# A change to a kernel

A Trainium2 kernel in Tile. Each change is traced through the code before it is run; then its result is given, and at the end why.

## The inputs

From the reference program:

~~~python
D_MODEL = 1024
BATCH = 1
SEQ = 512
DEPTH = 2
GRID_W = 64
CTX_LEN = 256
N_BRANCH = 4
MIX_W = D_MODEL // N_BRANCH
HEAD_DIM = 64
N_HEADS = MIX_W // HEAD_DIM
MLSTM_CHUNK = 128
DECAY_LORA = 32
ICLR_LORA = 32
GATE_LORA = 64
RWKV_GN_EPS = 64e-5
Q_LORA = 192
KV_LORA = 128
QK_NOPE = 64
QK_ROPE = 32
V_HEAD = HEAD_DIM
ROPE_BASE = 10000.0
Q_BLOCK = 128
LRU_C = 8.0
CONV_W = 4
LRU_BLOCKS = N_HEADS
LRU_BS = MIX_W // LRU_BLOCKS
D_FF = 4 * D_MODEL
ALPHA = (2 * DEPTH) ** 0.25
BETA = (8 * DEPTH) ** -0.25
LN_EPS = 1e-5
RMS_EPS = 1e-6
MLSTM_COLS = 4 * MIX_W + 4 * N_HEADS
RWKV_COLS = 3 * MIX_W + 2 * DECAY_LORA + 2 * ICLR_LORA + GATE_LORA
MLA_COLS = Q_LORA + KV_LORA + QK_ROPE
LRU_COLS = MIX_W
IN_WIDTHS = (N_BRANCH * D_MODEL, MLSTM_COLS, RWKV_COLS, MLA_COLS, LRU_COLS)
D_IN = N_BRANCH * D_MODEL + MLSTM_COLS + RWKV_COLS + MLA_COLS + LRU_COLS
kernel_name = 'hybrid_flow_trunk_mlstm_rwkv7_mla_rglru'
~~~

The reference program's inputs, by name, type and shape:

~~~text
x: float32 [1, 512, 1024]
c: float32 [1, 1024]
ctx: float32 [1, 256, 1024]
c_ctx: float32 [1024]
w_mod: float32 [2, 1024, 6144]
b_mod: float32 [2, 6144]
w_in: float32 [2, 1024, 6704]
mlstm_gate_b: float32 [2, 2, 2, 4]
mlstm_norm_g: float32 [2, 256]
rwkv_mu: float32 [2, 960]
rwkv_w0: float32 [2, 2, 256]
rwkv_w2: float32 [2, 2, 32, 256]
rwkv_a0: float32 [2, 2, 256]
rwkv_a2: float32 [2, 2, 32, 256]
rwkv_g2: float32 [2, 64, 256]
rwkv_kk: float32 [2, 256]
rwkv_ka: float32 [2, 256]
rwkv_rk: float32 [2, 4, 64]
rwkv_gn_g: float32 [2, 256]
mla_qn_g: float32 [2, 192]
mla_kvn_g: float32 [2, 128]
mla_wuq: float32 [2, 192, 384]
mla_wuk: float32 [2, 128, 256]
mla_wuv: float32 [2, 128, 256]
lru_conv_w: float32 [2, 4, 256]
lru_conv_b: float32 [2, 256]
lru_wa: float32 [2, 2, 4, 64, 64]
lru_ba: float32 [2, 2, 256]
lru_wx: float32 [2, 2, 4, 64, 64]
lru_bx: float32 [2, 2, 256]
lru_lambda: float32 [2, 2, 256]
w_branch: float32 [2, 4, 256, 1024]
w_out: float32 [2, 1024, 1024]
ln1_g: float32 [2, 1024]
ln1_b: float32 [2, 1024]
w_ff1: float32 [2, 1024, 4096]
w_ff2: float32 [2, 4096, 1024]
ln2_g: float32 [2, 1024]
ln2_b: float32 [2, 1024]
~~~

## The kernel

This version passes the check below. Parts that the changes do not touch are left out, as marked.

~~~python
from contextlib import ExitStack
import numpy as np
import concourse.bass as bass
import concourse.bacc as bacc
import concourse.tile as tile
from concourse import mybir
from concourse.bass_utils import run_bass_kernel_spmd
F32 = mybir.dt.float32
F32R = mybir.dt.float32r
BF16 = mybir.dt.bfloat16
AF = mybir.ActivationFunctionType
ALU = mybir.AluOpType
AX = mybir.AxisListType
PSUM = bass.MemoryType.PSUM
DRAM = bass.MemoryType.DRAM
D = 1024
NCTX = 256
NLAT = 512
T = NCTX + NLAT
DEPTH = 2
# ... lines 21 to 23 left out
VEC = {}
_n = 0
for _name, _w in [
    ("b_mod", 48), ("mu", 8), ("w0", 4), ("a0", 4), ("kk", 2), ("ka", 2), ("rk", 2), ("gn", 2),
# ... lines 28 to 33 left out
SMC = {}
_n = 0
for _name, _w in [("w2a2", 512), ("g2", 256), ("wuq0", 512), ("wuk", 256), ("wuq1", 512), ("wuv", 256)]:
    SMC[_name] = (_n, _w)
    _n += _w
NSM = _n
CST = {}
# ... lines 41 to 47 stand in the diff
NCST = _n
IP = dict(r0=32, k0=33, v0=34, r1=35, k1=36, v1=37, wdad=38, cqgd=39, lru0=40, lru1=41, cq0=42, ckv=43, mix2=44,
          mq0=45, mk0=46, mv0=47, mo0=48, mq1=49, mk1=50, mv1=51, mo1=52)
NIP = 53
def _inproj_columns():
    g = 4 * D
    ml = g
    rw = ml + 4 * MIX + 16
# ... lines 56 to 61 left out
    for i in range(2):
# ... lines 63 to 66 left out
        cols[IP[f"mq{i}"]] = r128(ml + i * 128)
        cols[IP[f"mk{i}"]] = r128(ml + 256 + i * 128)
        cols[IP[f"mv{i}"]] = r128(ml + 512 + i * 128)
        cols[IP[f"mo{i}"]] = r128(ml + 768 + i * 128)
# ... lines 71 to 80 left out
def _constants():
    c = np.zeros((128, NCST), np.float32)
    put = lambda n, a: c.__setitem__((slice(0, a.shape[0]), slice(CST[n][0], CST[n][0] + a.shape[1])), a)
    i = np.arange(128)
    put("ident", np.eye(128, dtype=np.float32))
    put("bones", (i[:, None] // 64 == i[None, :] // 64).astype(np.float32))
    put("ones", np.ones((128, 128), np.float32))
# ... lines 88 to 91 left out
    put("msc", np.concatenate([m0, m1], 1).astype(np.float32))
    tt, ss = i[:, None] % 64, np.arange(64)[None, :]
    put("mut", np.concatenate([ss < tt, ss > tt], 1).astype(np.float32))
    lev = []
    for l in range(6):
        b = 1 << l
        m = ((tt // b) ^ (ss // b)) == 1
        lev.append(np.where(m, -1.0 if l == 0 else 1.0, 0.0))
    put("lev", np.concatenate(lev, 1).astype(np.float32))
    put("id2", (tt == ss).astype(np.float32))
    rope = np.zeros((128, 769), np.float32)
    rope[0:64] = (np.arange(769) % 128 != 0).astype(np.float32)[None]
    q = 8
    inv = (1.0 / (np.float32(10000.0) ** (np.arange(q, dtype=np.float32) / np.float32(q)))).astype(np.float32)
    row = np.repeat(np.arange(NLAT // 64, dtype=np.float32), 64)
    col = np.tile(np.arange(64, dtype=np.float32), NLAT // 64)
    ar = (row[:, None] * inv).astype(np.float32)
    ac = (col[:, None] * inv).astype(np.float32)
# ... lines 110 to 115 stand in the diff
    put("selmod", sel)
    return c
def _kblocks(w):
    k, n = w.shape
    return w.reshape(k // 128, 128, n // 128, 128).transpose(2, 1, 0, 3)
def _layout(inp):
    g = {k: np.asarray(v) for k, v in inp.items()}
# ... lines 123 to 128 left out
    win = np.zeros((DEPTH, NIP, 128, 8, 128), np.float32)
    for i in range(NIP):
        ix = np.array(cols[i])
        w = g["w_in"][:, :, np.maximum(ix, 0)]
        w = np.where(ix >= 0, w, np.float32(0.0)) if (ix < 0).any() else w
# ... lines 134 to 139 left out
    vec = np.zeros((DEPTH, 128, NVEC), np.float32)
    def pv(name, arr):
# ... lines 142 to 166 left out
    sm = np.zeros((DEPTH, 128, NSM), np.float32)
# ... lines 168 to 180 left out
    sm[:, :, o:o + 512] = wuq[:, 0:128]
    o = SMC["wuq1"][0]
    sm[:, 0:64, o:o + 512] = wuq[:, 128:192]
    o = SMC["wuk"][0]
    sm[:, :, o:o + 256] = g["mla_wuk"]
    o = SMC["wuv"][0]
    sm[:, :, o:o + 256] = g["mla_wuv"]
    lruw = np.zeros((DEPTH, 128, 1024), np.float32)
# ... lines 189 to 191 left out
                c0 = ((t * 2 + d) * 2 + gi) * 128
                lruw[:, 0:64, c0:c0 + 64] = g[nm][:, d, 2 * t]
                lruw[:, 64:128, c0 + 64:c0 + 128] = g[nm][:, d, 2 * t + 1]
    a["lruw"] = lruw
    a["sm"] = sm
    a["cst"] = _constants()
    i = np.arange(128)
# ... lines 199 to 207 stand in the diff
        self.tc, self.nc, self.ins, self.out = tc, tc.nc, ins, out
        self.dbg = dbg or {}
        self.depth = depth
        self.stop = stop
    def dump(self, name, ap):
        if name in self.dbg:
            self.nc.sync.dma_start(self.dbg[name], ap)
    def c(self, name, rows=slice(0, 128), a=0, b=None):
        o, w = CST[name]
        return self.cst[rows, o + a:o + (w if b is None else b)]
    def v(self, name, i=0, rows=slice(0, 128)):
        o = VEC[name][0] + i
        return self.vec[rows, o:o + 1]
    def dv(self, name, i=0, rows=slice(0, 128)):
        o = self.dvo[name] + i
        return self.dvec[rows, o:o + 1]
    def bias(self, val):
        i = self.bidx[val]
        return self.cbias[:, i:i + 1]
    def f(self, nm, shape=(128, T), dt=F32):
        return self.sp.tile(list(shape), dt, tag="f", name=nm, bufs=NF)
    def k(self, nm, shape=(128, T), dt=F32):
        return self.sp.tile(list(shape), dt, tag="k", name=nm, bufs=NK)
    def sbt(self, nm, shape, tag=None, bufs=1, dt=F32):
        return self.sp.tile(list(shape), dt, tag=tag or nm, name=nm, bufs=bufs)
    def fp(self, nm):
        return self.pp.tile([128, 512], F32, tag="fp", name=nm, bufs=2)
    def kp(self, nm):
        return self.pp.tile([128, 512], F32, tag="kp", name=nm, bufs=2)
# ... lines 237 to 266 left out
        if key is not None and key in self.wcache:
            return self.wcache[key]
        raw = self.wp.tile([128, 1024], F32, tag="wraw", bufs=2, name="wraw")
        nc.sync.dma_start(raw, src)
        hi = self.wp.tile([128, 1024], F32R, tag="whi", bufs=2, name="whi")
# ... lines 272 to 278 left out
    def ps_full(self):
        return self.pp.tile([128, 1024], F32, tag="m2", name="m2", bufs=2 if self.full else 1), 256
    def ps_one(self, a0, wide=False):
# ... lines 282 to 289 left out
    def ps_for(self, rngs, wide=False):
        return self.ps_full() if len(rngs) == 2 else self.ps_one(rngs[0][0], wide)
# ... lines 292 to 294 left out
    def tick(self):
        t, self.pe = self.pe + 1.0, 0.0
        return t
    def mm3(self, ps, off, w, ks, act, aks, rngs):
        nc = self.nc
        (whi, wlo), (ahi, alo) = w, act
# ... lines 301 to 307 left out
    def mmf(self, ps, lhsT, rhs_fn, rngs, off, start=True, stop=True):
        self.pe += sum(b - a for a, b in rngs) * 0.00168
        for a, b in rngs:
            self.nc.tensor.matmul(ps[:, a + off:b + off], lhsT=lhsT, rhs=rhs_fn(a, b), start=start, stop=stop)
# ... lines 312 to 314 left out
        ps, off = self.ps_for(self.ranges(full))
# ... lines 316 to 322 left out
        nc.scalar.activation(th, ccs, AF.Tanh, scale=0.5)
# ... lines 324 to 332 left out
    def mod_block(self, l, blk):
        nc = self.nc
        ps = self.fp("pmod")
# ... lines 336 to 344 left out
        pq = self.fp("pq")
# ... lines 346 to 352 left out
    def layer(self, l):
        nc, tc = self.nc, self.tc
        self.l = l
        full = self.full = l < DEPTH - 1
        with ExitStack() as ctx:
            self.pp = ctx.enter_context(tc.tile_pool(name=f"psum{l}", bufs=1, space=PSUM, reuse_waits="tile"))
# ... lines 359 to 379 left out
        for _ in range(min(n, len(self.todo))):
            self.mod_block(*self.todo.pop(0))
    def derived(self):
# ... lines 383 to 391 left out
        V = lambda nm: self.vec[:, VEC[nm][0]:VEC[nm][0] + VEC[nm][1]]
# ... lines 393 to 412 left out
    def norm_scales(self, which):
# ... lines 414 to 422 left out
        V = lambda nm: self.vec[:, VEC[nm][0]:VEC[nm][0] + 8].unsqueeze(2).to_broadcast([128, 8, 2])
# ... lines 424 to 446 left out
        self.cqgd = self.k("cqgd")
        if self.l == 0:
            self.identb = self.cp.tile([128, 128], BF16, name="identb")
            nc.vector.tensor_copy(self.identb, self.c("ident"))
# ... lines 451 to 455 left out
        self.smr = self.k("smr")
# ... lines 457 to 459 left out
        time = [0.0, 0.0]
        live = [True, True]
# ... lines 462 to 478 left out
    def gates(self, n, first):
        nc = self.nc
        full = self.full
        q0 = 0 if full else 256
        R = self.ranges(full)
# ... lines 484 to 490 left out
            raw = self.wp.tile([128, 256], F32, tag="wbraw", bufs=2, name="wbraw")
            nc.sync.dma_start(raw, self.ins["wbr"][self.l, n, dt])
            hi = self.wp.tile([128, 256], F32R, tag="wbhi", bufs=2, name="wbhi")
# ... lines 494 to 508 left out
    def merge_last(self):
        nc = self.nc
        q0 = 0 if self.full else 256
        self.zs = ([], [])
        for dt, _ in enumerate(self.gates(1, False)):
# ... lines 514 to 522 left out
    def post(self, l):
        nc = self.nc
        full = self.full
        q0 = 0 if full else 256
# ... lines 527 to 537 left out
        def proj(srcs, act, which, last):
# ... lines 539 to 542 left out
            for gi, (rng, col) in enumerate(groups if last else [(None, None)]):
# ... lines 544 to 547 left out
                for n, et in enumerate(ets):
                    w = self.load_w(*srcs(et))
                    rr = [rng] if last else allr
                    ps, off = self.ps_for(rr, True)
                    self.mm3(ps, off, w, range(8), act, range(8), rr)
                    for (a, b), j in ([(rng, col)] if last else ([(LAT, 0), (CTX, 1)] if full else [(LAT, 0)])):
                        nc.vector.scalar_tensor_tensor(x[et][:, a:b], ps[:, a + off:b + off], gm[:, et, j:j + 1],
                                                       x[et][:, a:b], op0=ALU.mult, op1=ALU.add)
                    if last:
# ... lines 557 to 561 left out
                if last:
# ... lines 563 to 566 left out
        for _ in gens[0]:
            pass
        def ff1(q, i, fa, rr):
            w = self.load_w(self.ins["wf1"][l, 8 * q + i], ("1", q, i))
            ps, off = self.ps_for(rr, True)
            self.mm3(ps, off, w, range(8), self.h, range(8), rr)
            a, b = rr[0][0], rr[-1][1]
            rl = self.k("rl")
            nc.scalar.activation(rl[:, a:b], ps[:, a + off:b + off], AF.Relu)
            nc.gpsimd.tensor_tensor(rl[:, a:b], rl[:, a:b], rl[:, a:b], op=ALU.mult)
            self.split(fa[0][i][:, a:b], fa[1][i][:, a:b], rl[:, a:b])
        for q in range(4):
            fa = ([self.f("fhi", dt=F32R) for _ in range(8)], [self.k("flo", dt=F32R) for _ in range(8)])
            if q == 0:
                g1 = gens[1]
                for i in range(nredo):
                    ff1(q, i, fa, [groups[0][0]])
                    for _ in range(26 // nredo):
                        next(g1, None)
                for _ in g1:
                    pass
                for i in reversed(range(nredo)):
                    ff1(q, i, fa, [groups[1][0]])
                for i in range(nredo, 8):
                    ff1(q, i, fa, allr)
            else:
                for i in range(8):
                    ff1(q, i, fa, allr)
            gens = proj(lambda et: (self.ins["wf2"][l, q, et], ("2", q, et)), fa, 2, q == 3)
        for g in gens:
            for _ in g:
# ... lines 598 to 610 left out
    def layer_norm(self, x, s, rng, col, which):
# ... lines 612 to 615 left out
        R = slice(a, b)
        nxt = which == 1 or l + 1 < self.depth
        ps = self.fp("pmu")[:, 0:n]
        for i in range(2):
            nc.tensor.matmul(ps, lhsT=self.c("ones"), rhs=s[i][:, R], start=(i == 0), stop=(i == 1))
        sq = self.stats(rng)
# ... lines 622 to 630 left out
        ps = self.fp("pvar")[:, 0:n]
        for i in range(2):
            nc.tensor.matmul(ps, lhsT=self.c("ones"), rhs=sq[i][:, R], start=(i == 0), stop=(i == 1))
        rs = sq[0]
# ... lines 635 to 656 left out
    def lru(self):
        nc = self.nc
        f3 = self.f
        W = [(0, 256), (256, 768)]
        for t in range(2):
# ... lines 662 to 666 left out
            lw = f3("lruw")
# ... lines 668 to 715 left out
    def mla(self):
        nc = self.nc
        full = self.full
        f3 = self.f
        R = self.ranges(full)
        q0 = 0 if full else 256
        W = self.ranges(True)
        w1, w2 = f3("mlaw1"), f3("mlaw2")
        nc.sync.dma_start(w1, self.ins["sm"][self.l, :, 768:1536])
        nc.sync.dma_start(w2, self.ins["sm"][self.l, :, 1536:2304])
        def rms(parts, n, g, rngs, lo):
            sq = f3("sq")
            ps, off = self.ps_for(rngs)
            for i, (x, rows) in enumerate(parts):
                nc.scalar.activation(sq[rows, lo:T], x[rows, lo:T], AF.Square)
                self.mmf(ps, self.c("ones", rows), lambda a, b: sq[rows, a:b], rngs, off,
                         start=(i == 0), stop=(i == len(parts) - 1))
                if i + 1 < len(parts):
                    sq = f3("sq")
            rs = f3("rs")
            nc.scalar.activation(rs[:, lo:T], ps[:, lo + off:T + off], AF.Ln, scale=1.0 / n, bias=self.bias(1e-6))
            nc.scalar.activation(rs[:, lo:T], rs[:, lo:T], AF.Exp, scale=-0.5)
            for (x, rows), gg in zip(parts, g):
                nc.vector.scalar_tensor_tensor(x[rows, lo:T], x[rows, lo:T], gg, rs[rows, lo:T], op0=ALU.mult, op1=ALU.mult)
        A = slice(0, 128)
        L = slice(0, 64)
        ps, off = self.inproj("ckv", True)
        ckv = f3("ckv")
        nc.scalar.activation(ckv, ps[:, off:off + T], AF.Copy)
        rms([(ckv, A)], 128, [self.v("kvn")], W, 0)
        yield self.tick()
        ps, off = self.inproj("cq0", full)
        cq0 = f3("cq0")
        nc.scalar.activation(cq0[:, q0:T], ps[:, q0 + off:T + off], AF.Copy)
        rms([(cq0, A), (self.cqgd, L)], 192, [self.v("qn", 0), self.v("qn", 1, L)], R, q0)
        yield self.tick()
        ps, off = self.inproj("mix2", True)
        kr = f3("kr")
        self.rope(ps, off, kr, W)
# ... lines 755 to 769 stand in the diff
                ps, off = self.ps_full()
                self.mmf(ps[0:64], w1[:, 512 + 64 * h:576 + 64 * h], lambda a, b: ckv[:, a:b], W, off)
                kh = f3("kh")
                nc.scalar.activation(kh[0:64, :], ps[0:64, off:off + T], AF.Copy)
                nc.gpsimd.tensor_scalar(kh[64:96, :], kr[64:96, :], 1.0, 0.0, op0=ALU.mult, op1=ALU.add)
                ks.append(kh)
                ps, off = self.ps_for(self.ranges(full))
                self.mmf(ps, w1[:, 128 * h:128 * h + 128], lambda a, b: cq0[:, a:b], R, off, stop=False)
                self.mmf(ps, w2[L, 128 * h:128 * h + 128], lambda a, b: self.cqgd[L, a:b], R, off, start=False)
                qh = f3("qh")
                nc.scalar.activation(qh[0:64, q0:T], ps[0:64, q0 + off:T + off], AF.Copy)
                self.rope(ps, off, qh, R)
                qs.append(qh)
                yield self.tick()
            o = f3("omla")
            for a0, nk in blocks:
                pts = []
                for e in range(2):
                    ps, _ = self.ps_full()
                    for a, b in W:
# ... lines 790 to 792 left out
                    st = self.sbt("fst", [128, 4], bufs=4)
                    nc.vector.tensor_reduce(st[:, 0:1], ps[:, 256:256 + nk], axis=AX.X, op=ALU.max)
                    nc.vector.tensor_scalar(st[:, 1:2], st[:, 0:1], -scale, 0.0, op0=ALU.mult, op1=ALU.add)
                    p = f3("p")
                    nc.scalar.activation(p[:, 0:nk], ps[:, 256:256 + nk], AF.Exp, bias=st[:, 1:2], scale=scale,
                                         accum_out=st[:, 2:3])
                    nc.vector.reciprocal(st[:, 3:4], st[:, 2:3])
                    nc.gpsimd.tensor_scalar(p[:, 0:nk], p[:, 0:nk], st[:, 3:4], 0.0, op0=ALU.mult, op1=ALU.add)
                    pt = f3("pt")
                    for k0 in range(0, nk // 128, 4):
                        kn = min(4, nk // 128 - k0)
                        pq = self.fp("pq")
                        for i in range(kn):
                            nc.tensor.transpose(pq[:, 128 * i:128 * i + 128], p[:, 128 * (k0 + i):128 * (k0 + i) + 128],
                                                self.c("ident"))
                        nc.scalar.activation(pt[:, 128 * k0:128 * (k0 + kn)], pq[:, 0:128 * kn], AF.Copy)
                    pts.append(pt)
                    yield self.tick()
                po = self.fp("po")
# ... lines 812 to 819 stand in the diff
            self.store_o(2, pair, o)
            yield self.tick()
    def rope(self, ps, off, dst, rngs):
        nc = self.nc
        P, S = slice(64, 96), slice(96, 128)
        if len(rngs) == 2:
            nc.scalar.activation(dst[P, 0:256], ps[P, off:off + 256], AF.Copy)
        lat = slice(256 + off, 768 + off)
        tmp = self.f("frope")[:, 0:NLAT]
        nc.vector.tensor_tensor(dst[P, 256:768], ps[P, lat], self.c("rope", P, 0, NLAT), op=ALU.mult)
        nc.vector.tensor_tensor(tmp[P], ps[S, lat], self.c("rope", S, 0, NLAT), op=ALU.mult)
        nc.vector.tensor_tensor(dst[P, 256:768], dst[P, 256:768], tmp[P], op=ALU.add)
    def mlstm(self):
        nc = self.nc
        full = self.full
        f3 = self.f
        G = slice(0, 36)
        W = self.ranges(True)
# ... lines 838 to 843 left out
        t1 = f3("t1")
        nc.vector.scalar_tensor_tensor(t1[G], lf[G], -1.0, lf[G], op0=ALU.mult, op1=ALU.min)
        nc.scalar.activation(t1[G], t1[G], AF.Exp)
        nc.scalar.activation(t1[G], t1[G], AF.Ln, bias=self.bias(1.0)[G])
# ... lines 848 to 884 left out
        nc.vector.tensor_tensor(v3(t1[G]), v3(q1[G]), bcast(ue), op=ALU.add)
# ... lines 886 to 888 left out
        for i in range(6):
            pq = self.fp("pq")
            nc.tensor.transpose(pq[:, 0:128], q1[:, 128 * i:128 * i + 128], self.c("ident"))
            nc.tensor.transpose(pq[:, 128:256], q2[:, 128 * i:128 * i + 128], self.c("ident"))
# ... lines 893 to 897 left out
        for pair in range(2):
            yield from self.mlstm_pair(pair, u, sp, tk)
    def mlstm_pair(self, pair, u, sp, tk):
        nc = self.nc
        full = self.full
        f3 = self.f
        W = self.ranges(True)
        q0 = 0 if full else 256
        c0 = q0 // 128
        fp = self.fp
        ps, off = self.inproj(f"mk{pair}", True)
# ... lines 909 to 911 left out
        ps, off = self.inproj(f"mv{pair}", True)
# ... lines 913 to 915 left out
        kt = f3("mkt")
        vt = f3("mvt", (128, 6, 2, 65))
        nc.gpsimd.memset(vt, 1.0)
        for src, dst in ((k, kt), (v, vt)):
            for i0 in (0, 3):
                pq = fp("pq")
                for i in range(3):
                    nc.tensor.transpose(pq[:, 128 * i:128 * i + 128], src[:, 128 * (i0 + i):128 * (i0 + i) + 128], self.c("ident"))
# ... lines 924 to 928 left out
        ps, off = self.inproj(f"mq{pair}", full)
# ... lines 930 to 932 left out
        ps, off = self.inproj(f"mo{pair}", full)
# ... lines 934 to 936 left out
        st = f3("mst", (128, 2, 6, 65))
        qsc = []
        id36 = CST["ident"][0]
        for d in range(2):
# ... lines 941 to 954 left out
            pq = fp("pst")
# ... lines 956 to 967 left out
        for d in range(2):
            for (ca, cb) in groups:
                n = cb - ca
                pts = []
                for e in range(2):
# ... lines 973 to 978 left out
                    for i in range(n):
                        nc.scalar.activation(de[:, 128 * i:128 * i + 128], pd[:, 128 * i:128 * i + 128], AF.Exp,
                                             bias=tk[:, ca + i, 0, d, r - 32 * d:r - 32 * d + 1])
# ... lines 982 to 986 left out
                    pt = f3("mpt")
# ... lines 988 to 1019 left out
        sq = f3("msq")
# ... lines 1021 to 1028 left out
        while i < 6:
            m = min(4, 6 - i)
            pq = fp("pq")
            for j in range(m):
                nc.tensor.transpose(pq[:, 128 * j:128 * j + 128], hs[:, 128 * (i + j):128 * (i + j) + 128], self.c("ident"))
# ... lines 1034 to 1037 left out
    def shifted(self, name, idx, dst, full=True):
        nc = self.nc
        ps, off = self.inproj(name, full)
# ... lines 1041 to 1055 left out
    def rwkv(self):
        nc = self.nc
        full = self.full
        lo = 0 if full else 256
        wd = self.k("kwdad")
        for p in range(2):
            r, k, v = self.k("kr"), self.k("kk"), self.k("kv")
            self.shifted(f"r{p}", 3 * p, r, full)
            yield 8.0
            if p == 0:
                self.shifted("cqgd", 7, self.cqgd, full)
                nc.scalar.activation(self.cqgd[B, lo:T], self.cqgd[B, lo:T], AF.Tanh, scale=0.5)
                nc.vector.tensor_scalar(self.cqgd[B, lo:T], self.cqgd[B, lo:T], 0.5, 0.5, op0=ALU.mult, op1=ALU.add)
                yield 8.0
                self.shifted("wdad", 6, wd)
                for d in range(2):
                    x = slice(64 * d, 64 * d + 32)
                    nc.scalar.activation(wd[x], wd[x], AF.Tanh)
# ... lines 1074 to 1077 left out
            yield 8.0
            yield from self.rwkv_pair(p, wd, r, k, v)
    def rwkv_pair(self, p, wd, r, k, v):
        nc = self.nc
        full = self.full
        W = self.ranges(True)
        R = self.ranges(full)
# ... lines 1085 to 1266 stand in the diff
                nc.vector.tensor_tensor(VT, VT, p3, op=ALU.subtract)
# ... lines 1268 to 1313 stand in the diff
                    nc.scalar.activation(dst, py[:, 64 * d:64 * d + 64], AF.Copy)
                else:
                    nc.vector.tensor_tensor(dst, dst, py[:, 64 * d:64 * d + 64], op=ALU.add)
        return S2
_OUT = (128, 8, NLAT)
def kernel(**inputs):
# ... lines 1320 to 1328 left out
~~~

## The check

Each version is built for the chip and then run in the instruction-level simulator with its race detector on. The run must end, and the outputs must be finite and agree with the reference within bounds. A version can fail by a data race, a semaphore race, a deadlock, NaN or inf, wrong values, a read of memory that it has not written, or a refusal by the build. The simulator fills memory that was never written with NaN and refuses most reads of bytes that still belong to an earlier tile. Tile gives a tile its slot at its first write; tiles of one tag take their slots in the order in which the code first writes them, while other ready work may be reordered; a deadlock over slots is found when the kernel is built. The race detector takes semaphore waits and drains, with what follows from them, as order. Queue order serves between TensorE's matmuls and transposes, except in the row-tile case below; on another engine it does not order a compute instruction's write after an earlier compute instruction's read, whatever the distance. It also counts as data races, when nothing orders them, two engines on one PSUM bank and 32-partition quadrant, reads included; two matmuls from different row tiles of one tiling mode into one bank and quadrant; and two Pool instructions in which different Q7 cores both read or both write the same 16 partitions, the cores being counted from each operand's start partition. A wait on an engine's compute instruction covers its earlier compute instructions. Most reads of SBUF or PSUM bytes last written under another tensor's name are refused, padding included.

## Change 1, to the kernel above

~~~diff
--- before.py
+++ after.py
@@ -41,7 +41,7 @@
 _n = 0
 for _name, _w in [
     ("ident", 128), ("bones", 128), ("ones", 128), ("msc", 256), ("mut", 128), ("lev", 384), ("id2", 64),
-    ("rope", 769), ("selmod", 2),
+    ("rope", 769), ("rst64", 64 * 2 + 1), ("selmod", 2),
 ]:
     CST[_name] = (_n, _w)
     _n += _w
@@ -110,6 +110,7 @@
     rope[64:96, 0:NLAT] = np.concatenate([np.cos(ar), np.cos(ar), np.cos(ac), np.cos(ac)], 1).T
     rope[96:128, 0:NLAT] = np.concatenate([-np.sin(ar), np.sin(ar), -np.sin(ac), np.sin(ac)], 1).T
     put("rope", rope)
+    put("rst64", np.broadcast_to((np.arange(129) % 64 != 0).astype(np.float32)[None], (128, 129)))
     sel = np.zeros((4, 2), np.float32)
     sel[0, 0] = sel[2, 0] = 1.0
     sel[1, 1] = sel[3, 1] = 1.0
@@ -199,9 +200,10 @@
     a["mml"] = np.concatenate([np.where(i[:, None] <= i[None, :], 0.0, -1e30),
                                np.where(i[:, None] >= i[None, :], 0.0, -1e30)], 1).astype(np.float32)
     return {k: np.ascontiguousarray(v) for k, v in a.items()}
+GC = 2
 A, B = slice(0, 64), slice(64, 128)
 CTX, LAT = (0, NCTX), (NCTX, T)
-NF, NK = 16, 17
+NF, NK = 15, 19
 RATE = (1.0, 1.0)
 class Trunk:
     def __init__(self, tc, ins, out, dbg=None, depth=DEPTH, stop=None):
@@ -755,15 +757,16 @@
         self.ifg = kr
         nc.scalar.activation(self.ifg[0:16], ps[0:16, off:off + T], AF.Identity, bias=self.v("gate_b", 0, slice(0, 16)))
         yield self.tick()
-        vts = [f3("vt").rearrange("p (a b) -> p a b", b=256) for _ in range(2)]
-        for i in range(6):
-            pv = self.fp("pv")
-            nc.tensor.matmul(pv[:, 0:256], lhsT=ckv[:, 128 * i:128 * i + 128], rhs=w2[:, 512:768], start=True, stop=True)
-            nc.scalar.activation(vts[i // 3][:, i % 3, :], pv[:, 0:256], AF.Copy)
-        yield self.tick()
         scale = 96.0 ** -0.5
         blocks = [(256 + 128 * i, 768) for i in range(4)] + ([(0, 256), (128, 256)] if full else [])
         for pair in range(2):
+            vt = f3("vt").rearrange("p (a b) -> p a b", b=128)
+            for i0 in (0, 3):
+                pv = self.fp("pv")
+                for i in range(3):
+                    nc.tensor.matmul(pv[:, 128 * i:128 * i + 128], lhsT=ckv[:, 128 * (i0 + i):128 * (i0 + i) + 128],
+                                     rhs=w2[:, 512 + 128 * pair:640 + 128 * pair], start=True, stop=True)
+                nc.scalar.activation(vt[:, i0:i0 + 3, :], pv[:, 0:384].rearrange("p (a b) -> p a b", b=128), AF.Copy)
             qs, ks = [], []
             for e in range(2):
                 h = 2 * pair + e
@@ -812,8 +815,7 @@
                 n = nk // 128
                 for i in range(n):
                     for e in range(2):
-                        h = 2 * pair + e
-                        nc.tensor.matmul(po[64 * e:64 * e + 64, 0:128], lhsT=vts[i // 3][:, i % 3, 64 * h:64 * h + 64],
+                        nc.tensor.matmul(po[64 * e:64 * e + 64, 0:128], lhsT=vt[:, i, 64 * e:64 * e + 64],
                                          rhs=pts[e][:, 128 * i:128 * i + 128], start=(i == 0), stop=(i == n - 1))
                 nc.vector.tensor_copy(o[:, a0:a0 + 128], po[:, 0:128])
                 yield self.tick()
@@ -1085,182 +1087,192 @@
         q0 = 0 if full else 256
         t3 = self.k
         kp = self.kp
+        def bones(x, a, b, lhsT=None):
+            ps = kp("kpw")[:, 0:b - a]
+            nc.tensor.matmul(ps, lhsT=self.c("bones") if lhsT is None else lhsT, rhs=x[:, a:b], start=True, stop=True)
+            return ps
         kk = t3("kkn")
         sq = t3("ksq")
         nc.scalar.activation(sq, k, AF.Square, scale=self.v("kk", p))
-        ps, off = self.ps_full()
-        self.mmf(ps, self.c("bones"), lambda a, b: sq[:, a:b], W, off)
         rs = t3("krs")
-        nc.vector.tensor_scalar(rs, ps[:, off:off + T], 1e-12, None, op0=ALU.max)
+        for a, b in W:
+            ps = bones(sq, a, b)
+            nc.vector.tensor_scalar(rs[:, a:b], ps, 1e-12, None, op0=ALU.max)
         nc.scalar.activation(rs, rs, AF.Ln)
         nc.scalar.activation(rs, rs, AF.Exp, scale=-0.5)
         nc.vector.scalar_tensor_tensor(kk, k, self.v("kk", p), rs, op0=ALU.mult, op1=ALU.mult)
         yield 4.0
         y = t3("ky")
         written = set()
-        nch, nc_ = T // 64, NCTX // 64
-        plan = [(i, nc_ - 1 - i if i < nc_ else nch - 1 - (i - nc_)) for i in range(nch)]
+        ng, ngc = T // (64 * GC), NCTX // (64 * GC)
+        plan = [(GC * i, GC * (ngc - 1 - i if i < ngc else ng - 1 - (i - ngc))) for i in range(ng)]
         S = self.sbt("kS", [128, 2, 64], bufs=2)
         nc.vector.memset(S, 0.0)
         un = {}
         for est in self.rwkv_prep(p, plan[0], wd, r, k, v, kk, un, None):
             yield est
-        for i in range(nch):
+        for i in range(ng):
             nun = {}
-            if i + 1 < nch:
+            if i + 1 < ng:
                 nxt = self.rwkv_prep(p, plan[i + 1], wd, r, k, v, kk, nun, un)
                 yield next(nxt)
-            S = self.rwkv_step(un, plan[i], y, S, full or i >= nc_, written, i + 1 == nch)
-            yield 4.0
-            if i + 1 < nch:
+            for st in range(GC):
+                S = self.rwkv_step(un, plan[i], (st, GC - 1 - st), y, S, full or i >= ngc, written,
+                                   i + 1 == ng and st + 1 == GC)
+                yield 5.0
+            if i + 1 < ng:
                 for est in nxt:
                     yield est
             un = nun
-        t1 = t3("kn1")
-        ps, off = self.ps_for(R)
-        self.mmf(ps, self.c("bones"), lambda a, b: y[:, a:b], R, off)
-        nc.vector.scalar_tensor_tensor(y[:, q0:T], ps[:, q0 + off:T + off], -1.0 / 64, y[:, q0:T], op0=ALU.mult, op1=ALU.add)
-        nc.scalar.activation(t1[:, q0:T], y[:, q0:T], AF.Square)
-        ps, off = self.ps_for(R)
-        self.mmf(ps, self.c("bones"), lambda a, b: t1[:, a:b], R, off)
-        nc.scalar.activation(t1[:, q0:T], ps[:, q0 + off:T + off], AF.Ln, scale=1.0 / 64, bias=self.bias(64e-5))
-        nc.scalar.activation(t1[:, q0:T], t1[:, q0:T], AF.Exp, scale=-0.5)
-        nc.vector.scalar_tensor_tensor(y[:, q0:T], y[:, q0:T], self.v("gn", p), t1[:, q0:T], op0=ALU.mult, op1=ALU.mult)
-        yield 5.0
-        t2 = t3("kn2")
-        nc.vector.scalar_tensor_tensor(t2[:, q0:T], r[:, q0:T], self.v("rk", p), k[:, q0:T], op0=ALU.mult, op1=ALU.mult)
-        ps, off = self.ps_for(R)
-        self.mmf(ps, self.c("bones"), lambda a, b: t2[:, a:b], R, off)
-        nc.vector.tensor_tensor(t2[:, q0:T], ps[:, q0 + off:T + off], v[:, q0:T], op=ALU.mult)
-        nc.vector.tensor_tensor(y[:, q0:T], y[:, q0:T], t2[:, q0:T], op=ALU.add)
-        ps, off = self.ps_for(R)
-        self.mmf(ps, self.smr[B, 512 + 128 * p:640 + 128 * p], lambda a, b: self.cqgd[B, a:b], R, off)
-        nc.vector.tensor_tensor(y[:, q0:T], ps[:, q0 + off:T + off], y[:, q0:T], op=ALU.mult)
+        t1, t2 = t3("kn1"), t3("kn2")
+        for a, b in R:
+            n = slice(a, b)
+            nc.vector.scalar_tensor_tensor(y[:, n], bones(y, a, b), -1.0 / 64, y[:, n], op0=ALU.mult, op1=ALU.add)
+            nc.scalar.activation(t1[:, n], y[:, n], AF.Square)
+            nc.scalar.activation(t1[:, n], bones(t1, a, b), AF.Ln, scale=1.0 / 64, bias=self.bias(64e-5))
+            nc.scalar.activation(t1[:, n], t1[:, n], AF.Exp, scale=-0.5)
+            nc.vector.scalar_tensor_tensor(y[:, n], y[:, n], self.v("gn", p), t1[:, n], op0=ALU.mult, op1=ALU.mult)
+            yield 4.0
+            nc.vector.scalar_tensor_tensor(t2[:, n], r[:, n], self.v("rk", p), k[:, n], op0=ALU.mult, op1=ALU.mult)
+            nc.vector.tensor_tensor(t2[:, n], bones(t2, a, b), v[:, n], op=ALU.mult)
+            nc.vector.tensor_tensor(y[:, n], y[:, n], t2[:, n], op=ALU.add)
+            ps = bones(self.cqgd[B], a, b, self.smr[B, 512 + 128 * p:640 + 128 * p])
+            nc.vector.tensor_tensor(y[:, n], ps, y[:, n], op=ALU.mult)
+            yield 4.0
         self.store_o(1, p, y)
         yield 5.0
     def rwkv_prep(self, p, pos, wd, r, k, v, kk, un, prev):
         nc = self.nc
-        step = pos[1] - pos[0]
-        stop = pos[1] + (1 if step > 0 else -1)
+        N2 = 2 * GC
+        NT = 64 * GC
+        w0, w1 = pos[0] // GC, pos[1] // GC
+        step = w1 - w0
+        stop = w1 + (1 if step > 0 else -1)
         stop = stop if stop >= 0 else None
         def both(ap):
-            return ap.rearrange("p (w t) -> p w t", t=64)[:, pos[0]:stop:step, :]
+            return ap.rearrange("p (w t) -> p w t", t=NT)[:, w0:stop:step, :].rearrange("p d (c k) -> p d c k", k=64)
         kp = self.kp
-        g1, g2, t1, t2 = self.k("kg1"), self.k("kg2"), self.k("kt1"), self.k("kt2")
-        b64 = lambda ap: ap.rearrange("p (d k) -> p d k", d=2)
-        KR, SA, SB = (b64(g1[:, 256 * i:256 * i + 256]) for i in range(3))
-        BT, BK, Vf = b64(g2[:, 0:256]), b64(g2[:, 256:512]), b64(g2[:, 512:640])
-        lw, ta, c, cm, E, Ei = (b64(t1[:, 128 * i:128 * i + 128]) for i in range(6))
-        UT, V, VT, ML, P0, P1 = (b64(t2[:, 128 * i:128 * i + 128]) for i in range(6))
-        ka, kd = ta, c
-        pz = [kp("kpz"), kp("kpz")]
+        gs = [self.k("kg") for _ in range(4)]
+        tA, tB, tC = (self.k("kt") for _ in range(3))
+        wide = lambda t: t[:, 0:128 * N2].rearrange("p (n k) -> p n k", k=128)
+        thin = lambda t, i: t[:, 64 * N2 * i:64 * N2 * i + 64 * N2].rearrange("p (n k) -> p n k", k=64)
+        dc = lambda ap: ap.rearrange("p (d c) k -> p d c k", d=2)
+        dk = lambda ap: ap.rearrange("p (d c) k -> p d (c k)", d=2)
+        KR, SA, SB, BT = (wide(t) for t in gs)
+        Vf, I, WA, WB = (thin(t, 2) for t in gs)
+        lw, ta, c = (thin(tA, i) for i in range(3))
+        E, Ei, UT = (thin(tB, i) for i in range(3))
+        BK, ML = wide(tC), thin(tC, 2)
         for d in range(2):
             x = slice(64 * d, 64 * d + 64)
+            pz = kp("kpz")
             for i in range(2):
-                nc.tensor.matmul(pz[d][:, 64 * i:64 * i + 64], lhsT=self.smr[x, 256 * i + 128 * p:256 * i + 128 * p + 128],
-                                 rhs=wd[x, 64 * pos[d]:64 * pos[d] + 64], start=True, stop=True)
-        for d in range(2):
-            nc.scalar.activation(lw[:, d], pz[d][:, 0:64], AF.Tanh, bias=self.dv("w0h", 2 * d + p), scale=0.5)
-            nc.scalar.activation(ta[:, d], pz[d][:, 64:128], AF.Tanh, bias=self.dv("a0h", 2 * d + p), scale=0.5)
+                nc.tensor.matmul(pz[:, NT * i:NT * i + NT], lhsT=self.smr[x, 256 * i + 128 * p:256 * i + 128 * p + 128],
+                                 rhs=wd[x, 64 * pos[d]:64 * pos[d] + NT], start=True, stop=True)
+            nc.scalar.activation(dk(lw)[:, d], pz[:, 0:NT], AF.Tanh, bias=self.dv("w0h", 2 * d + p), scale=0.5)
+            nc.scalar.activation(dk(ta)[:, d], pz[:, NT:2 * NT], AF.Tanh, bias=self.dv("a0h", 2 * d + p), scale=0.5)
         kc = -0.5 * EXPMH
         nc.vector.tensor_scalar(lw, lw, kc, kc, op0=ALU.mult, op1=ALU.add)
-        one = self.c("ones", b=64)
-        nc.vector.tensor_tensor_scan(c[:, 0], one, lw[:, 0], 0.0, op0=ALU.mult, op1=ALU.add)
-        nc.vector.tensor_tensor_scan(c[:, 1][:, ::-1], one, lw[:, 1][:, ::-1], 0.0, op0=ALU.mult, op1=ALU.add)
-        sm = self.sbt("ksm", [128, 5, 2], bufs=3)
+        nc.vector.tensor_tensor_scan(dk(c)[:, 0], self.c("rst64", a=0, b=NT), dk(lw)[:, 0], 0.0, op0=ALU.mult, op1=ALU.add)
+        nc.vector.tensor_tensor_scan(dk(c)[:, 1][:, ::-1], self.c("rst64", a=1, b=NT + 1)[:, ::-1], dk(lw)[:, 1][:, ::-1], 0.0,
+                                     op0=ALU.mult, op1=ALU.add)
+        sm = self.sbt("ksm", [128, 5, 2, GC], bufs=3)
         m, e, f, en, em = (sm[:, i] for i in range(5))
+        c4 = dc(c)
         for d in range(2):
-            nc.vector.tensor_copy(m[:, d:d + 1], c[:, d, 31 + d:32 + d])
-            nc.vector.tensor_tensor(e[:, d:d + 1], c[:, d, 63 - 63 * d:64 - 63 * d], m[:, d:d + 1], op=ALU.subtract)
+            nc.vector.tensor_copy(m[:, d], c4[:, d, :, 31 + d])
+            nc.vector.tensor_tensor(e[:, d], c4[:, d, :, 63 - 63 * d], m[:, d], op=ALU.subtract)
         nc.scalar.activation(en, m, AF.Exp, scale=-1.0)
+        nc.vector.tensor_tensor(e[:, 0, 0:GC - 1], e[:, 0, 0:GC - 1], m[:, 0, 1:GC], op=ALU.add)
+        nc.vector.tensor_tensor(e[:, 1, 1:GC], e[:, 1, 1:GC], m[:, 1, 0:GC - 1], op=ALU.add)
         if prev is not None:
-            nc.vector.tensor_tensor(em, prev["e"], m, op=ALU.add)
-            nc.scalar.activation(prev["f"], em, AF.Exp)
+            pe = prev["e"]
+            nc.vector.tensor_tensor(pe[:, 0, GC - 1:GC], pe[:, 0, GC - 1:GC], m[:, 0, 0:1], op=ALU.add)
+            nc.vector.tensor_tensor(pe[:, 1, 0:1], pe[:, 1, 0:1], m[:, 1, GC - 1:GC], op=ALU.add)
+            nc.scalar.activation(prev["f"], pe, AF.Exp)
         un.update(e=e, f=f)
-        nc.vector.tensor_tensor(cm, c, m.unsqueeze(2).to_broadcast([128, 2, 64]), op=ALU.subtract)
-        yield 4.0
-        nc.scalar.activation(E, cm, AF.Exp)
-        nc.scalar.activation(Ei, cm, AF.Exp, scale=-1.0)
+        nc.vector.tensor_tensor(dc(c), dc(c), m.unsqueeze(3).to_broadcast([128, 2, GC, 64]), op=ALU.subtract)
+        yield 5.0
+        nc.scalar.activation(E, c, AF.Exp)
+        nc.scalar.activation(Ei, c, AF.Exp, scale=-1.0)
+        KR4, E4, kk4 = dc(KR), dc(E), both(kk)
         if self.full or pos[0] >= NCTX // 64:
-            nc.vector.tensor_tensor(KR[:, :, 64:128], both(r), E, op=ALU.mult)
+            nc.vector.tensor_tensor(KR4[:, :, :, 64:128], both(r), E4, op=ALU.mult)
         else:
             nc.gpsimd.memset(KR[:, :, 64:128], 0.0)
-        kk2 = both(kk)
-        nc.vector.tensor_tensor(KR[:, 0, 1:64], kk2[:, 0, 1:64], E[:, 0, 0:63], op=ALU.mult)
-        nc.vector.tensor_tensor(KR[:, 1, 0:63], kk2[:, 1, 0:63], E[:, 1, 1:64], op=ALU.mult)
+        nc.vector.tensor_tensor(KR4[:, 0, :, 1:64], kk4[:, 0, :, 1:64], E4[:, 0, :, 0:63], op=ALU.mult)
+        nc.vector.tensor_tensor(KR4[:, 1, :, 0:63], kk4[:, 1, :, 0:63], E4[:, 1, :, 1:64], op=ALU.mult)
         for d in range(2):
-            t = 63 * d
-            nc.vector.tensor_tensor(KR[:, d, t:t + 1], kk2[:, d, t:t + 1], en[:, d:d + 1], op=ALU.mult)
-        nc.vector.tensor_scalar(kd, ta, self.dv("kaB", p), self.dv("kaA", p), op0=ALU.mult, op1=ALU.add)
-        nc.vector.tensor_tensor(kd, kd, both(k), op=ALU.mult)
-        nc.vector.tensor_scalar(ka, ta, 0.5, 0.5, op0=ALU.mult, op1=ALU.add)
-        nc.vector.tensor_tensor(ka, ka, kk2, op=ALU.mult)
-        nc.vector.tensor_tensor(BK[A, :, 0:64], ka[A], Ei[A], op=ALU.mult)
-        nc.vector.tensor_tensor(BK[A, :, 64:128], kd[A], Ei[A], op=ALU.mult)
-        nc.gpsimd.tensor_tensor(BK[B, :, 64:128], ka[B], Ei[B], op=ALU.mult)
-        nc.gpsimd.tensor_tensor(BK[B, :, 0:64], kd[B], Ei[B], op=ALU.mult)
+            nc.vector.tensor_tensor(KR4[:, d, :, 63 * d], kk4[:, d, :, 63 * d], en[:, d], op=ALU.mult)
+        nc.vector.tensor_scalar(lw, ta, self.dv("kaB", p), self.dv("kaA", p), op0=ALU.mult, op1=ALU.add)
+        nc.vector.tensor_tensor(dc(lw), dc(lw), both(k), op=ALU.mult)
+        nc.vector.tensor_scalar(ta, ta, 0.5, 0.5, op0=ALU.mult, op1=ALU.add)
+        nc.vector.tensor_tensor(dc(ta), dc(ta), kk4, op=ALU.mult)
+        nc.vector.tensor_tensor(BK[A, :, 0:64], ta[A], Ei[A], op=ALU.mult)
+        nc.vector.tensor_tensor(BK[A, :, 64:128], lw[A], Ei[A], op=ALU.mult)
+        nc.gpsimd.tensor_tensor(BK[B, :, 64:128], ta[B], Ei[B], op=ALU.mult)
+        nc.gpsimd.tensor_tensor(BK[B, :, 0:64], lw[B], Ei[B], op=ALU.mult)
         un.update(KR=KR)
-        WA, WB = self.sbt("kWA", [128, 2, 64], bufs=2), self.sbt("kWB", [128, 2, 64], bufs=2)
-        pv = kp("kpv")
+        pv = thin(kp("kpv"), 0)
         for d in range(2):
-            n = slice(64 * pos[d], 64 * pos[d] + 64)
-            nc.tensor.matmul(pv[A, 64 * d:64 * d + 64], lhsT=v[B, n], rhs=self.c("ident", B, 64, 128), start=True, stop=True)
-            nc.tensor.matmul(pv[B, 64 * d:64 * d + 64], lhsT=v[A, n], rhs=self.c("ident", A, 0, 64), start=True, stop=True)
-        s3 = lambda ap: ap[:, 0:128].rearrange("p (a b) -> p a b", b=64)
-        nc.scalar.activation(WB[A], s3(pv)[A], AF.Copy)
-        nc.scalar.activation(WA[B], s3(pv)[B], AF.Copy)
+            for j in range(GC):
+                n = slice(64 * (pos[d] + j), 64 * (pos[d] + j) + 64)
+                nc.tensor.matmul(pv[A, d * GC + j, :], lhsT=v[B, n], rhs=self.c("ident", B, 64, 128), start=True, stop=True)
+                nc.tensor.matmul(pv[B, d * GC + j, :], lhsT=v[A, n], rhs=self.c("ident", A, 0, 64), start=True, stop=True)
+        nc.scalar.activation(WB[A], pv[A], AF.Copy)
+        nc.scalar.activation(WA[B], pv[B], AF.Copy)
         un.update(WA=WA, WB=WB)
-        yield 3.0
-        msc = self.c("msc").rearrange("p (d k) -> p d k", d=2)
-        pA, pB = kp("kpA"), kp("kpB")
-        for n in range(2):
-            nc.tensor.matmul(pA[:, 128 * n:128 * n + 128], lhsT=BK[A, n, :], rhs=KR[A, n, :], start=True, stop=True)
-            nc.tensor.matmul(pB[:, 128 * n:128 * n + 128], lhsT=BK[B, n, :], rhs=KR[B, n, :], start=True, stop=True)
-        nc.vector.tensor_tensor(SA, b64(pA[:, 0:256]), msc, op=ALU.mult)
-        nc.vector.tensor_tensor(SB, b64(pB[:, 0:256]), msc, op=ALU.mult)
+        yield 4.0
+        msc = self.c("msc").rearrange("p (d k) -> p d k", d=2).unsqueeze(2).to_broadcast([128, 2, GC, 128])
+        pA, pB = wide(kp("kpA")), wide(kp("kpB"))
+        for n in range(N2):
+            nc.tensor.matmul(pA[:, n, :], lhsT=BK[A, n, :], rhs=KR[A, n, :], start=True, stop=True)
+            nc.tensor.matmul(pB[:, n, :], lhsT=BK[B, n, :], rhs=KR[B, n, :], start=True, stop=True)
+        nc.vector.tensor_tensor(dc(SA), dc(pA), msc, op=ALU.mult)
+        nc.vector.tensor_tensor(dc(SB), dc(pB), msc, op=ALU.mult)
         un.update(SA=SA, SB=SB)
-        pU = kp("kpU")
-        for n in range(2):
-            o = pU[:, 64 * n:64 * n + 64]
-            nc.tensor.matmul(o[A], lhsT=KR[A, n, 0:64], rhs=BK[A, n, 0:64], start=True, stop=True)
-            nc.tensor.matmul(o[B], lhsT=KR[B, n, 0:64], rhs=BK[B, n, 64:128], start=True, stop=True)
-        nc.vector.tensor_tensor(UT, s3(pU), self.c("mut").rearrange("p (d k) -> p d k", d=2), op=ALU.mult)
-        pt = kp("kpt")
-        for n in range(2):
-            nc.tensor.transpose(pt[:, 128 * n:128 * n + 128], BK[:, n, :], self.c("ident"))
-        nc.scalar.activation(BT, b64(pt[:, 0:256]), AF.Copy)
+        pU = thin(kp("kpU"), 0)
+        for n in range(N2):
+            nc.tensor.matmul(pU[A, n, :], lhsT=KR[A, n, 0:64], rhs=BK[A, n, 0:64], start=True, stop=True)
+            nc.tensor.matmul(pU[B, n, :], lhsT=KR[B, n, 0:64], rhs=BK[B, n, 64:128], start=True, stop=True)
+        nc.vector.tensor_tensor(dc(UT), dc(pU), self.c("mut").rearrange("p (d k) -> p d k", d=2).unsqueeze(2)
+                                .to_broadcast([128, 2, GC, 64]), op=ALU.mult)
+        pt = wide(kp("kpt"))
+        for n in range(N2):
+            nc.tensor.transpose(pt[:, n, :], BK[:, n, :], self.c("ident"))
+        nc.scalar.activation(BT, pt, AF.Copy)
         un.update(BT=BT)
-        pi = kp("kpi")
-        for d in range(2):
-            o = pi[:, 64 * d:64 * d + 64]
-            nc.tensor.matmul(o[A], lhsT=SA[B, d, 0:64], rhs=WA[B, d, :], start=True, stop=True)
-            nc.tensor.matmul(o[B], lhsT=SB[A, d, 0:64], rhs=WB[A, d, :], start=True, stop=True)
-        I = self.sbt("kI", [128, 2, 64], bufs=2)
-        nc.scalar.activation(I, s3(pi), AF.Copy)
+        pi = thin(kp("kpi"), 0)
+        for n in range(N2):
+            nc.tensor.matmul(pi[A, n, :], lhsT=SA[B, n, 0:64], rhs=WA[B, n, :], start=True, stop=True)
+            nc.tensor.matmul(pi[B, n, :], lhsT=SB[A, n, 0:64], rhs=WB[A, n, :], start=True, stop=True)
+        nc.scalar.activation(I, pi, AF.Copy)
         un.update(I=I)
-        yield 3.0
-        lev = lambda l, rows=slice(0, 128): self.c("lev", rows, 64 * l, 64 * l + 64).unsqueeze(1).to_broadcast([rows.stop - rows.start, 2, 64])
-        id2 = self.c("id2").unsqueeze(1).to_broadcast([128, 2, 64])
+        yield 4.0
+        lev = lambda l, rows=slice(0, 128): self.c("lev", rows, 64 * l, 64 * l + 64).unsqueeze(1).to_broadcast([rows.stop - rows.start, N2, 64])
+        id2 = self.c("id2").unsqueeze(1).to_broadcast([128, N2, 64])
+        V, VT, P = lw, ta, c
+        MLs = (ML, E, Ei)
         nc.vector.tensor_tensor(V[A], SA[A, :, 0:64], lev(0, A), op=ALU.mult)
         nc.vector.tensor_tensor(V[B], SB[B, :, 0:64], lev(0, B), op=ALU.mult)
         nc.vector.tensor_tensor(V, V, id2, op=ALU.add)
         nc.gpsimd.tensor_tensor(VT, UT, lev(0), op=ALU.mult)
         nc.gpsimd.tensor_tensor(VT, VT, id2, op=ALU.add)
         for l in range(1, 6):
-            nc.gpsimd.tensor_tensor(ML, UT, lev(l), op=ALU.mult)
-            p1 = s3(kp("kp1"))
-            for n in range(2):
+            ml = MLs[l % 3]
+            nc.gpsimd.tensor_tensor(ml, UT, lev(l), op=ALU.mult)
+            p1 = thin(kp("kp1"), 0)
+            for n in range(N2):
                 for X in (A, B):
-                    nc.tensor.matmul(p1[X, n, :], lhsT=ML[X, n, :], rhs=V[X, n, :], start=True, stop=True)
-            P = (P0, P1)[l % 2]
+                    nc.tensor.matmul(p1[X, n, :], lhsT=ml[X, n, :], rhs=V[X, n, :], start=True, stop=True)
             nc.scalar.activation(P, p1, AF.Copy)
             pp = kp("kp2")
-            p2, p3 = s3(pp), s3(pp[:, 128:256])
-            for n in range(2):
+            p2, p3 = thin(pp, 0), thin(pp, 1)
+            for n in range(N2):
                 for X in (A, B):
                     nc.tensor.matmul(p2[X, n, :], lhsT=VT[X, n, :], rhs=P[X, n, :], start=True, stop=True)
             if l < 5:
-                for n in range(2):
+                for n in range(N2):
                     for X in (A, B):
                         nc.tensor.matmul(p3[X, n, :], lhsT=P[X, n, :], rhs=VT[X, n, :], start=True, stop=True)
                 nc.vector.tensor_tensor(V, V, p2, op=ALU.subtract)
@@ -1268,46 +1280,49 @@
             else:
                 nc.vector.tensor_tensor(Vf, V, p2, op=ALU.subtract)
                 un.update(V=Vf)
-            yield 3.0
-    def rwkv_step(self, u, pos, y, S, need_y, written, last):
+            yield 4.0
+    def rwkv_step(self, u, pos, ci, y, S, need_y, written, last):
         nc = self.nc
         kp = self.kp
+        cd = [d * GC + ci[d] for d in range(2)]
+        s3 = lambda ap: ap[:, 0:128].rearrange("p (a b) -> p a b", b=64)
+        sel = lambda ap: ap[:, cd[0]:cd[1] + 1:cd[1] - cd[0], :]
         WA, WB = u["WA"], u["WB"]
-        s3 = lambda ap: ap[:, 0:128].rearrange("p (a b) -> p a b", b=64)
         px = kp("kpx")
         for d in range(2):
             o = px[:, 64 * d:64 * d + 64]
             for X in (A, B):
-                nc.tensor.matmul(o[X], lhsT=u["KR"][X, d, 0:64], rhs=S[X, d, :], start=True, stop=True)
+                nc.tensor.matmul(o[X], lhsT=u["KR"][X, cd[d], 0:64], rhs=S[X, d, :], start=True, stop=True)
         X_ = self.sbt("kX", [128, 2, 64], bufs=2)
-        nc.vector.tensor_tensor(X_, u["I"], s3(px), op=ALU.add)
+        nc.vector.tensor_tensor(X_, sel(u["I"]), s3(px), op=ALU.add)
         pq = kp("kpq")
         for d in range(2):
             o = pq[:, 64 * d:64 * d + 64]
             for X in (A, B):
-                nc.tensor.matmul(o[X], lhsT=u["V"][X, d, :], rhs=X_[X, d, :], start=True, stop=True)
-        nc.vector.tensor_scalar(WA[A], s3(pq)[A], -1.0, None, op0=ALU.mult)
-        nc.scalar.activation(WB[B], s3(pq)[B], AF.Copy, scale=-1.0)
+                nc.tensor.matmul(o[X], lhsT=u["V"][X, cd[d], :], rhs=X_[X, d, :], start=True, stop=True)
+        nc.vector.tensor_scalar(sel(WA)[A], s3(pq)[A], -1.0, None, op0=ALU.mult)
+        nc.scalar.activation(sel(WB)[B], s3(pq)[B], AF.Copy, scale=-1.0)
         S2 = S
         if not last:
             S2 = self.sbt("kS", [128, 2, 64], bufs=2)
             pst = kp("kps")
             for d in range(2):
                 o = pst[:, 64 * d:64 * d + 64]
-                nc.tensor.matmul(o[A], lhsT=u["BT"][:, d, 0:64], rhs=WA[:, d, :], start=True, stop=True)
-                nc.tensor.matmul(o[B], lhsT=u["BT"][:, d, 64:128], rhs=WB[:, d, :], start=True, stop=True)
+                nc.tensor.matmul(o[A], lhsT=u["BT"][:, cd[d], 0:64], rhs=WA[:, cd[d], :], start=True, stop=True)
+                nc.tensor.matmul(o[B], lhsT=u["BT"][:, cd[d], 64:128], rhs=WB[:, cd[d], :], start=True, stop=True)
             nc.vector.tensor_tensor(S2, S, s3(pst), op=ALU.add)
-            nc.vector.tensor_tensor(S2, S2, u["f"].unsqueeze(2).to_broadcast([128, 2, 64]), op=ALU.mult)
+            for d in range(2):
+                nc.vector.tensor_scalar(S2[:, d], S2[:, d], u["f"][:, d, ci[d]:ci[d] + 1], None, op0=ALU.mult)
         if need_y:
             py = kp("kpy")
             for d in range(2):
                 o = py[:, 64 * d:64 * d + 64]
                 for X in (A, B):
-                    nc.tensor.matmul(o[X], lhsT=S[X, d, :], rhs=u["KR"][X, d, 64:128], start=True, stop=False)
-                nc.tensor.matmul(o[A], lhsT=WA[:, d, :], rhs=u["SA"][:, d, 64:128], start=False, stop=True)
-                nc.tensor.matmul(o[B], lhsT=WB[:, d, :], rhs=u["SB"][:, d, 64:128], start=False, stop=True)
+                    nc.tensor.matmul(o[X], lhsT=S[X, d, :], rhs=u["KR"][X, cd[d], 64:128], start=True, stop=False)
+                nc.tensor.matmul(o[A], lhsT=WA[:, cd[d], :], rhs=u["SA"][:, cd[d], 64:128], start=False, stop=True)
+                nc.tensor.matmul(o[B], lhsT=WB[:, cd[d], :], rhs=u["SB"][:, cd[d], 64:128], start=False, stop=True)
             for d in range(2):
-                n = pos[d]
+                n = pos[d] + ci[d]
                 dst = y[:, 64 * n:64 * n + 64]
                 if n not in written:
                     written.add(n)
~~~

### Trace

1. Hunks in order.
 - CST: adds "rst64", 129 columns. `_constants` fills it with (i % 64 != 0).
 - Globals: `GC = 2`; tag "f" 16→15 slots, tag "k" 17→19.
 - `mla`: two "vt" tiles filled up front become one per pair, shape (6,128), filled in two `fp` banks.
 - `rwkv_pair`: `bones` helper on tag "kp" replaces `ps_full`/`ps_for`; the unit of work becomes a group of two 64-wide chunks; the tail runs per range.
 - `rwkv_prep`: 4 "kg" and 3 "kt" tiles replace kg1, kg2, kt1, kt2 and the tags kWA, kWB, kI; "ksm" becomes [128,5,2,GC]; two chunks per direction.
 - `rwkv_step`: takes `ci`, indexes `cd[d] = d*GC + ci[d]`, and scales `S2` by a column of `u["f"]` per direction.

2. Scan masks. The forward scan uses columns 0..127, with zeros at 0 and 64, so the sum restarts at each chunk. The backward scan uses `a=1, b=NT+1` reversed: position 0 is index 128 (zero) and position 64 is index 64 (zero), matching t = 127 and t = 63. Those are the first steps of the two reversed chunks, so the restarts are right. `put` writes the columns on all 128 partitions.

3. Plan. ng = 768/128 = 6, ngc = 2. The positions are (0,2), (2,0), (4,10), (6,8), (8,6), (10,4). In `both`, (w0,w1) = (0,1), (1,0), (2,5), (3,4), (4,3), (5,2). For (1,0) the stop of -1 becomes None; for (5,2) the step is -3 and the stop 1, giving 5 then 2. No step is zero and each slice has exactly two entries. Direction 1 covers the context groups, then the latent groups, backwards.

4. Does `sel` pick properly? At st=0, ci=(0,1) and cd=[0,3]: slice 0:4:3 gives 0,3. At st=1, ci=(1,0) and cd=[1,2]: slice 1:3:1 gives 1,2. Both stay within the four units.

5. Tiles and banks. A "kg" tile is 768 columns: `wide` takes 0..511 and `thin(t,2)` takes 512..767, so Vf, I, WA and WB lie beside KR, SA, SB and BT without overlap. tA holds lw, ta, c; tB holds E, Ei, UT; tC holds BK and ML. `pz` uses 2*128 columns; pA, pB and pt use 512 columns, a full 2 KiB bank each. `thin(pp,0)` and `thin(pp,1)` fill one bank. Each `bones` output has at most 512 columns. These sizes are legal.

6. Tag "k" at its peak: cqgd, smr, kwdad, kr, kk, kv, kkn, ky make 8. The current group's four kg tiles bring 12, and the next prep's seven bring 19 = NK. Prep i's kt tiles have no reader after prep i, because V is finally written to Vf; they free up before prep i+1. By then ksq and krs are read out as well. The count fits with nothing spare.

7. Tag "f" in `mla`: w1, w2, ckv, cq0, kr, vt make 6; two kh, two qh and omla make 11; one pt, then a p and a second pt make 14. That is below 15. The peak in `mlstm` depends on lines left out.

8. MLs rotation: E and Ei are reused as ml for l = 1 and 2, after their last readers (KR and BK). c as `P` is overwritten after the subtraction and exponentials have read it. Tile's tracked dependencies supply the waits.

9. The decay factors. `e` starts as c(end) - m per chunk. `e[:, 0, 0:GC-1]` adds m of chunk 1; `e[:, 1, 1:GC]` adds m of chunk 0. That gives the transition inside a group. The transition across groups is added to `pe[:, 0, GC-1:GC]` and `pe[:, 1, 0:1]`. Both directions come out right.

10. Who writes `f`? `f` is `sm[:, 2]`, and its only write is `nc.scalar.activation(prev["f"], pe, AF.Exp)` under `if prev is not None`. So group i's `f` is written by the prep of group i+1. The internal transition has no write of its own in group i's prep.
 - Group 0: the next prep runs to its first yield at `yield next(nxt)` before the steps, so f0 is written before st=0. Good.
 - Middle group 3: prep 4 is started with prev = group 3, so f3 is written before its two steps. Good.
 - Last group 5: `if i + 1 < ng` is 6 < 6, false. No prep follows, and prep 5 wrote only f4.

11. Is f5 read? The call passes `i + 1 == ng and st + 1 == GC`. At i=5, st=0 this is True and False, so `last` is False. `rwkv_step` then enters `if not last:` and runs `nc.vector.tensor_scalar(S2[:, d], S2[:, d], u["f"][:, d, ci[d]:ci[d] + 1], ...)`, reading columns 0 (d=0) and 1 (d=1) of f5. In the version before, the last unit had one chunk and was `last`, so its unwritten `f` was never read. With two chunks the first needs it. `un.update(e=e, f=f)` only stores the view, so it does not close this.

12. What lies in those bytes? "ksm" has three slots. With slots taken in turn, group 5 shares one with group 2, whose `f` part was written under group 2's tile; m, e and en of the new tile are rewritten but f is not. So the read meets bytes of an earlier tile, which the simulator refuses; in a slot never used it would be NaN fill, again a read without a write. This happens in the first pair of layer 0, on every schedule.

13. Remaining places. `bones(self.cqgd[B], ...)` has lhsT and rhs both on partitions 64..127, legal. For a layer that is not full, R is the latent range, and y is written there by groups 2..5. SBUF grows by about 3024 (tags) + 516 (cst) - 3072 (kWA, kWB, kI) plus a little for ksm, well under 1 KiB; the total cannot be formed from the printed lines.

14. Weighing. Space and hidden slot peaks remain possible but unshown. The certain fault is the last group's first step reading `f`, which no instruction writes. The forecast is that the run stops there with a read of memory that the tile has not written.

Verdict before the run: it reads memory that it has not written, or goes out of bounds (chance of passing: 4 in 100).

### Result

The version deadlocked.

~~~text
DeadlockException: Deadlock detected!
Tile wbhi_22035 (needed by I-22037, InstActivation from kernel.py::240) is waiting for a slot of tag 'wbhi' (without tag= or offset=, a tile's tag is its name) of pool 'weights' (bufs=2); all of that tag's slots are held by wbhi_21939, wbhi_21987.
Tile wbraw_22129 (needed by I-22130, InstDMACopy from kernel.py::494) is waiting for a slot of tag 'wbraw' (without tag= or offset=, a tile's tag is its name) of pool 'weights' (bufs=2); all of that tag's slots are held by wbraw_22033, wbraw_22081.
Tile whi_12459 (needed by I-12461, InstActivation from kernel.py::240) is waiting for a slot of tag 'whi' (without tag= or offset=, a tile's tag is its name) of pool 'weights' (bufs=2); all of that tag's slots are held by whi_12345, whi_12402.
Tile fhi_11744 (needed by I-12341, InstActivation from kernel.py::240) is waiting for a slot of tag 'f' of pool 'slots' (bufs=15); all of that tag's slots are held by fhi_11737, fhi_11738, fhi_11739, fhi_11740, fhi_11741, fhi_11742, fhi_11743, x_11103, x_11105, x_11107, x_11109, x_11111, x_11113, x_11115, x_11117.
Tile wraw_12571 (needed by I-12572, InstDMACopy from kernel.py::272) is waiting for a slot of tag 'wraw' (without tag= or offset=, a tile's tag is its name) of pool 'weights' (bufs=2); all of that tag's slots are held by wraw_12457, wraw_12514.
If the tiles on a line above must be live at the same time, raise bufs= for their tag or give some of them another tag.
  line 1339, in kernel: with tile.TileContext(nc) as tc:
~~~

## Trying a fix

The decisive message line is tag `f`, `bufs=15`: eight `x` tiles and seven `fhi` hold every slot, and `fhi_11744`, the eighth, waits. In `post`, each quarter fills eight `fhi` before `proj` multiplies them into `x`, so none can leave: 8 + 8 = 16. `NF, NK = 15, 19` set this off; step 7 counted only `mla`. The `whi`, `wraw`, `wbhi` and `wbraw` lines (`bufs=2`) are likely weights queued behind it. A home for one `fhi` is needed. Restoring `NF` to 16 costs 3072 bytes per partition in an unknown total, whereas tag `k` has two new slots idle in `post`. Separately, steps 10 to 12 hold: the last group's `f` is read unwritten, so its own prep must write it.

~~~diff
--- before.py
+++ after.py
@@ -579,5 +579,6 @@
             self.split(fa[0][i][:, a:b], fa[1][i][:, a:b], rl[:, a:b])
         for q in range(4):
-            fa = ([self.f("fhi", dt=F32R) for _ in range(8)], [self.k("flo", dt=F32R) for _ in range(8)])
+            fa = ([self.f("fhi", dt=F32R) for _ in range(7)] + [self.k("fhi", dt=F32R)],
+                  [self.k("flo", dt=F32R) for _ in range(8)])
             if q == 0:
                 g1 = gens[1]
@@ -1186,4 +1187,5 @@
         nc.vector.tensor_tensor(e[:, 0, 0:GC - 1], e[:, 0, 0:GC - 1], m[:, 0, 1:GC], op=ALU.add)
         nc.vector.tensor_tensor(e[:, 1, 1:GC], e[:, 1, 1:GC], m[:, 1, 0:GC - 1], op=ALU.add)
+        nc.scalar.activation(f, e, AF.Exp)
         if prev is not None:
             pe = prev["e"]
~~~

Tag `f` then needs 8 + 7 = 15 slots in `post`. Tag `k` gains one tile per quarter against two added slots, so a demand that fitted 17 stays within 18 of 19. The early `f` holds the inner factor for every group; the next prep overwrites it with the full one before the steps. Pool sizes stay as they were. Left-out uses of both tags in layer 1, and races hidden by the deadlock, remain the risk. Chance of passing: 80 in 100.

The patched version passed the check.

The run confirms that 15 slots of tag `f` suffice once one `fhi` moves, and that tag `k` carries it; the patched version was not run on a chip. The patch cures the deadlock and gives up one spare `k` slot in `post`. No run left the `f` hunk out, so its need rests on the code alone. "the next prep overwrites it" fails for the last group, which has no next prep and keeps the early value. "idle in `post`" rests partly on left-out lines. Restoring `NF` to 16 would cost at least 3120 bytes per partition, not 3072: a tag's slots take the size of its largest tile, and `mvt` and `mst` on tag `f` hold 780 fp32 values each.

## Why change 1 failed

The rule comes from the message: tiles that must be live together must not outnumber the tag's `bufs`. Before the change `NF` was 16, which the `x` and `fhi` tiles of `post` filled exactly, with nothing spare.

The code shows a second fault, which no run reached: a value that only the next group's prep writes needs its own write for the last group, once a step there reads it.

On a chip. The build stops while the instructions are being ordered, so no program exists and nothing reaches a chip.

The trace in hindsight. Step 7 went wrong by omission: it counted tag "f" only in `mla` and named `mlstm` as the other possible peak. No step visited `post`, where the `fhi` list and the in-place uses of `x[et][:, a:b]` are printed. The tag of `x` is not printed at its creation; the message shows it.

Step 7's count of fourteen for `mla` stands on the printed lines: `frope` is last read in `rope`, before the `omla` and `p` tiles are written, so it does not raise that peak.

Steps 10 and 11 found a true second fault by the code, and the patched version writes `f` in every group's own prep. It was not reached, since the build stops first; step 14 ranked it first and was wrong that the run would stop there. Step 14 also called the remaining slot peaks unshown, although `post` shows enough to suspect one. What step 12 says of the bytes was not run.

To carry over. When a change lowers the slot count of a shared tag, or adds live tiles to it, count the tiles of that tag that must be live together in every user of it, unchanged functions included, before ranking any run-time fault.
